# A change to a kernel

A Trainium2 kernel in raw Bass. Each change is traced through the code before it is run; then its result is given, and at the end why.

## The inputs

From the reference program:

~~~python
D_MODEL = 1024
BATCH = 1
SEQ = 256
DEPTH = 2
CTX_LEN = 256
GRID_W = 64
HEAD_DIM = 64
N_Q_HEADS = 4
N_KV_HEADS = 2
Q_PER_KV = N_Q_HEADS // N_KV_HEADS
Q_W = N_Q_HEADS * HEAD_DIM
KV_W = N_KV_HEADS * HEAD_DIM
FOURIER_GROUPS = 4
FOURIER_GROUP_W = 64
F_W = FOURIER_GROUPS * FOURIER_GROUP_W
N_BRANCH = 4
BRANCH_W = 256
IN_W = 3 * (Q_W + 2 * KV_W) + F_W + N_BRANCH * D_MODEL
Q_BLOCK = 128
WINDOW = 128
NA_KH_MAX = 8
NA_KW = 16
ROPE_THETA = 10000.0
N_EXPERTS = 16
EXPERT_FF = 1024
EC_CAPACITY = 2
N_MOD = 6
DN_ALPHA = (2 * DEPTH) ** 0.25
DN_BETA = (8 * DEPTH) ** -0.25
LN_EPS = 1e-6
RMS_EPS = 1e-6
NEG_INF = -1e30
DEEPNORM_ALPHA = (2 * DEPTH) ** 0.25
DEEPNORM_BETA = (8 * DEPTH) ** -0.25
LN_EPS_2 = 1e-5
CONV_CH = D_MODEL
CONV_WIDTH = 31
SSM_INNER = D_MODEL
SSM_HEAD_DIM = 64
SSM_HEADS = SSM_INNER // SSM_HEAD_DIM
SSM_GROUPS = 2
SSM_HPG = SSM_HEADS // SSM_GROUPS
SSM_STATE = 128
SSM_CONV = 4
SSM_CHUNK = 128
EVEN_MIX = CONV_CH + SSM_INNER
GLA_HEADS = 4
def setup_inputs(seed=0):
    out = dict(first_inputs(seed))
    for name, value in second_inputs(seed + 1).items():
        if name != "x":
            out[name + "_2"] = value
    return out
def setup_inputs(seed=0):
    import zlib
    import numpy as np
    out = dict(_drawn_inputs(seed))
    spreads = {}
    factors = {'ctx': 8.0,
     'c_ctx': 3.891,
     'b_mod': 8.0,
     'qk_gain': 8.0,
     'sink_logit': 64.0,
     'na_rpb': 8.0,
     'even_conv_b_2': 8.0,
     'even_conv_ln_g_2': 8.0,
     'even_conv_ln_b_2': 8.0,
     'even_ssm_conv_b_2': 8.0,
     'even_d_skip_2': 8.0,
     'even_ssm_norm_g_2': 8.0,
     'odd_b_gate_2': 5.736,
     'odd_head_norm_g_2': 25.251}
    for name, (base, spread) in spreads.items():
        noise = np.random.default_rng([zlib.crc32(name.encode()), seed]).standard_normal(out[name].shape)
        drawn = base * np.exp(spread * noise) if base else spread * noise
        out[name] = __import__('jax').numpy.asarray(drawn.astype(out[name].dtype))
    for name, factor in factors.items():
        out[name] = (out[name] * factor).astype(out[name].dtype)
    return out
~~~

## The kernel

This version passes the check below. Parts that the changes do not touch are left out, as marked.

~~~python
from contextlib import ExitStack
import numpy as np
import concourse.bass as bass
from concourse import mybir
F32 = mybir.dt.float32
U32 = mybir.dt.uint32
ALU = mybir.AluOpType
ACT = mybir.ActivationFunctionType
AX = mybir.AxisListType
P = 128
D = 1024
KT = D // P
S = 256
TB = S // P
UNIT = 2048
UC = UNIT // KT
RING = 8
# ... lines 18 to 51 left out
CON, NCON = columns([
# ... lines 53 to 73 left out
def constants():
# ... lines 75 to 94 left out
    fold = lambda m: m.reshape(TB, P, S).transpose(1, 0, 2)
# ... lines 96 to 181 left out
    before, out = 0, []
# ... lines 183 to 186 left out
class Count:
    def __init__(self, engine):
        self.engine, self.n, self.turn, self.per = engine, {}, None, {}
    def at(self, sem, more=1, less=0):
        self.skip(sem, more)
        value = self.n[sem.name] - less
        assert value > 0, sem.name
        per = self.per.get(sem.name, 0)
        return value if self.turn is None or not per else self.turn * per + value
    def skip(self, sem, more):
        self.n[sem.name] = self.n.get(sem.name, 0) + more
# ... lines 198 to 201 left out
        self.count, self.times, self.per = count, times, {s.name: k for s, k in per}
# ... lines 203 to 217 left out
def build(nc, ap, out):
    units = ap["units"]
    n_units = units.shape[0] - PARKED
    with ExitStack() as ctx:
# ... lines 222 to 232 left out
        arena = sb("arena", 21504)
# ... lines 234 to 236 left out
        ps = ctx.enter_context(nc.psum_tensor("ps", [P, 8, 512], F32))
# ... lines 238 to 337 left out
        t1, t2 = part(0, KT, S, of=uflat(u)), part(KT * S, KT, S, of=uflat(u))
        fold, leftover = t2[:, KT - 2:KT, :], small[:, 768:1024]
        mem = h[:, :, S:]
        xq, xk = part(0, KT, S), part(6400, KT, S)
# ... lines 342 to 344 left out
        xo = part(10496, KT, S)
        relu2 = part(0, 4 * KT, S)
        fours = lambda at, of=arena: [part(at + 4 * P * i, 4, P, of=of) for i in range(4)]
        relu2_sums = [fours(8192 + UNIT * q) for q in range(4)]
        weight_sums = [fours(16384 + UNIT * q) for q in range(2)]
        token_sums = fours(CON["headmean"][0], con)
# ... lines 351 to 356 stand in the diff
        gate_token_sums = pairs_of(u)
        gate_weight_sums = [pairs_of(branch), fours(D, slots[:, :, :].rearrange("p a k -> p (a k)"))]
        gq, gk = part(0, 4, S), part(1024, 4, S)
        gv = part(2048, TB, D)
# ... lines 361 to 394 left out
        dve_step, act_step = sem("dve_step"), sem("act_step")
# ... lines 396 to 441 left out
        xo_ready = sem("memory_mix_kept")
# ... lines 443 to 445 left out
        weights_summed = sem("weight_blocks_summed")
        tokens_summed = sem("token_blocks_summed")
# ... lines 448 to 452 left out
        turned = sem("probs_turned")
# ... lines 454 to 467 left out
        def _(sp):
# ... lines 469 to 490 left out
            def fetch(s, released, unit):
                sp.wait_ge(units_used, released)
                sp.dma_start(ring[:, s, :], unit).then_inc(loaded[s], 16)
# ... lines 494 to 498 left out
            for i, (lo, hi) in enumerate(zip(gaps, gaps[1:])):
                more = sum(len(held) for _, held in PARKS[:i])
                rest = lo + (hi - lo) // RING * RING
# ... lines 502 to 579 left out
        def _(pe):
# ... lines 581 to 583 left out
            def unit():
# ... lines 585 to 602 left out
            def claim():
                n = state["product"]
                state["product"] += 1
                if n >= 4:
                    pe.wait_ge(products_taken, at(products_taken))
                return 2 * (n % 4)
# ... lines 609 to 614 left out
            def project(rhs, n, tiles=2, groups=1, arrived=None, middle=None, rests=0):
                g = claim()
                fill(rests, g)
                for q in range(groups):
                    w = unit()
                    for j in range(tiles):
                        for kt in range(KT):
                            if arrived and j == 0:
                                arrived(q * KT + kt)
                            last = nc.tensor.matmul(ps[:, g + j, 0:n], w[:, kt, j * P:(j + 1) * P],
                                                    rhs[:, q * KT + kt, 0:n], start=(q == 0 and kt == 0),
                                                    stop=(q == groups - 1 and kt == KT - 1))
                        if middle and q == groups // 2 and j == 0:
                            middle()
                    last.then_inc(units_used, 1)
            def seven_products(g, x, summed, sums, q=0, groups=1, arrived=None, beside=None, turned=False):
                w = unit()
                s, t = [two(sums[i]) for i in range(4)], [two(summed[i]) for i in range(4)]
                first, second = slice(0, P), slice(P, S)
                products = ((g, 0, two(w[:, 0:4, 0:P]), two(x[:, 0:4, first])),
                            (g, 1, two(w[:, 4:8, 0:P]), two(x[:, 4:8, first])),
                            (g + 1, 3, two(w[:, 4:8, P:UC]), t[3]), (g + 1, 0, s[0], t[0]), (g, 2, s[1], t[1]),
                            (g + 1, 1, s[2], t[2]), (g + 1, 2, s[3], two(x[:, 4:8, second])))
                for i, (bank, place, lhsT, rhs) in enumerate(products):
                    if arrived and i < 2:
                        arrived(8 * q + 4 * i + 3)
                    if beside and i == 2:
                        beside()
                    if turned:
                        lhsT, rhs = rhs, lhsT
                    if i == 2 and (groups == 1 or arrived):
                        pe.wait_ge(tokens_summed, at(tokens_summed, 0 if groups == 1 else 1))
                    if i == 3:
                        pe.wait_ge(weights_summed, at(weights_summed))
                    for k in range(4):
                        last = nc.tensor.matmul(ps[:, bank, place * P:(place + 1) * P], lhsT[:, k // 2, k % 2, :],
                                                rhs[:, k // 2, k % 2, :],
                                                start=(q == 0 and k == 0 and i in (0, 2)), stop=(q == groups - 1 and k == 3 and i in (4, 6)))
                last.then_inc(units_used, 1)
# ... lines 654 to 659 left out
            def squares(sq, n, g):
                for kt in range(KT):
                    if kt % 2 == 0:
                        pe.wait_ge(squares_ready, at(squares_ready))
                    last = nc.tensor.matmul(ps[:, g + 1, 0:n], mean, sq[:, kt, 0:n],
# ... lines 665 to 667 left out
            def shift_sum(folded, n, g):
                pe.wait_ge(part_folded, at(part_folded))
                nc.tensor.matmul(ps[:, g, 0:n], mean, folded[:, 0, 0:n], start=True, stop=True).then_inc(shift_summed, 1)
            def rest_and_squares(x, sq, rest, n, g):
                pe.wait_ge(rest_folded, at(rest_folded))
                nc.tensor.matmul(ps[:, g, 0:n], mean, rest[:, 0:n], start=True, stop=False)
                pe.wait_ge(squares_folded, at(squares_folded))
                nc.tensor.matmul(ps[:, g + 1, 0:n], mean, sq[:, 0, 0:n], start=True, stop=False)
# ... lines 676 to 680 left out
                for kt in (KT - 2, KT - 1):
                    last = nc.tensor.matmul(ps[:, g + 1, 0:n], mean, sq[:, kt, 0:n], start=False, stop=(kt == KT - 1))
                last.then_inc(squares_summed, 1)
            def normed_tile(kt):
                if kt < NORM_ACT:
                    pe.wait_ge(normed, at(normed))
                else:
                    pe.wait_ge(tail_normed, at(tail_normed))
# ... lines 689 to 697 stand in the diff
                count.skip(products_taken, 1)
                if between:
                    between()
                rest_and_squares(x, sq, rest, n, g)
                if after:
                    after()
            def modulation(s):
                w = [unit(), unit()]
# ... lines 706 to 725 left out
            g = claim()
# ... lines 727 to 738 left out
            state["unit"] += 1
            def keys_and_values():
                w = unit()
                g = claim()
# ... lines 743 to 752 left out
            def prepare(l, T):
                if l:
                    project(u, T, arrived=modulated)
# ... lines 756 to 764 left out
                g = claim()
                g2 = claim()
# ... lines 767 to 799 left out
            def mix_branches(l, T):
# ... lines 801 to 821 left out
                def turn(i, j):
# ... lines 823 to 832 left out
                    last.then_inc(turned, 1)
# ... lines 834 to 860 left out
                for chunk in range(16):
# ... lines 862 to 864 left out
                    sevens = l == 1 and chunk > 0
# ... lines 866 to 907 left out
            def layer(l):
# ... lines 909 to 934 left out
                project_and_normalize(merged[l], u, sq1, T, gated, gated[:, 1, :], after=shift_and_values,
                                      between=lambda: pe.wait_ge(memory_loaded, 16 * (l + 1)),
                                      arrived=lambda kt: pe.wait_ge(merged_step, 16 * l + 13 + kt // 2))
# ... lines 938 to 1006 left out
                beside = P // slots
# ... lines 1008 to 1015 left out
                def two_groups(turn):
                    def row_of(w, kt):
                        return w[kt] if isinstance(w, list) else w[:, kt, :]
                    def chunks(bank, lo, lhsT, kept, first):
# ... lines 1020 to 1025 left out
                        last.then_inc(units_used, beside)
# ... lines 1027 to 1040 left out
                    for half in range(TWO_GROUPS):
                        for e4 in range(GROUP):
# ... lines 1043 to 1048 left out
                            else:
                                for up in range(2):
                                    for p in range(pairs):
                                        chunks(2 * up + p, 0, xcur, kept, 4 * up + beside * p)
# ... lines 1053 to 1067 left out
                            else:
                                for p in range(pairs):
                                    chunks(5, p * UC, hid, kept, 8 + beside * p)
# ... lines 1071 to 1076 left out
                def late_units(lo, hi):
                    for n in range(lo, hi):
                        c, j, kt = n // (TB * KT), n // KT % TB, n % KT
                        if j == kt == 0:
                            late_unit["w"] = unit()
# ... lines 1082 to 1094 left out
                g = claim()
# ... lines 1096 to 1115 left out
            def values(g):
                w = unit()
# ... lines 1118 to 1120 left out
                                                start=(kt == 0), stop=(kt == KT - 1))
                last.then_inc(units_used, 1)
            def first_values():
                values(claim())
# ... lines 1125 to 1130 stand in the diff
                    pe.wait_ge(products_taken, n - 1)
                    count.skip(products_taken, 1)
# ... lines 1133 to 1138 stand in the diff
                            if c == 0 and j == 0:
                                normed_tile(kt)
                            last = nc.tensor.matmul(ps[:, g + j, 0:S], w[:, kt, j * P:(j + 1) * P], h[:, kt, 0:S],
                                                    start=(kt == 0), stop=(kt == KT - 1))
                    last.then_inc(units_used, 1)
                def scores(c):
# ... lines 1145 to 1149 left out
                    for b in range(TB):
                        for j in range(2):
                            last = nc.tensor.matmul(ps[:, score + c % 2, b * S:(b + 1) * S],
                                                    xq[:, 2 * c + j, b * P:(b + 1) * P], xk[:, 2 * c + j, :],
# ... lines 1154 to 1162 left out
                mixes = (own[1], own[1] + 1, score, score + 1)
# ... lines 1164 to 1185 left out
                pe.wait_ge(values_back, 16 * 3 * (l + 1))
                mix(0)
                turn(2)
                mix(1)
# ... lines 1190 to 1196 stand in the diff
                count.skip(tokens_summed, 1)
                for c in range(1, 16):
                    seven_products(claim(), h, token_sums, weight_sums[state["unit"] % 2])
                kept = at(squares_kept, 16) - 16
                g = 2 * (state["product"] % 4)
                for c in range(3):
                    own = claim()
                    for q in range(4):
                        seven_products(own, relu2[:, KT * q:KT * (q + 1), :], relu2_sums[q], weight_sums[state["unit"] % 2],
                                       q, 4, None if c else lambda kt: pe.wait_ge(squares_kept, kept + kt // 2 + 1))
                        if c == 2 and q == 0:
                            shift_sum(fold, S, g)
                project(relu2, S, groups=4)
                state["product"] += 1
                count.skip(products_taken, 1)
                rest_and_squares(t1, t2, leftover, S, g)
            def even_mixer():
                g = claim()
# ... lines 1215 to 1219 left out
                for c in range(4):
# ... lines 1221 to 1224 left out
                    if c == 1:
                        g = claim()
# ... lines 1227 to 1237 left out
                for b in range(TB):
                    g = claim()
# ... lines 1240 to 1244 left out
                bank = claim()
# ... lines 1246 to 1329 left out
            def odd_mixer():
# ... lines 1331 to 1339 left out
                def sevens(turned=False):
# ... lines 1341 to 1405 left out
                project_and_normalize(go, t1, t2, S, fold, leftover, after=first_keys, arrived=lambda kt: pe.wait_ge(go_ready, kt + 1))
# ... lines 1407 to 1414 left out
        def _(act):
            count = Count(act)
            at = count.at
            def link(instruction):
                instruction.then_inc(act_step, 1)
                act.wait_ge(act_step, at(act_step))
# ... lines 1421 to 1431 left out
            def normalize(x, sq, n, tiles, gain, shift, eps, table=None):
                load_log_exp()
                g = 2 * (state["product"] % 4)
                for kt in range(0, KT, 2):
                    act.wait_ge(centred, at(centred))
                    A(sq[:, kt:kt + 2, 0:n], x[:, kt:kt + 2, 0:n], ACT.Square).then_inc(squares_ready, 1)
# ... lines 1438 to 1449 left out
            def shifted_normalize(x, sq, n, tiles, gain, shift, eps):
                load_log_exp()
                g = 2 * (state["product"] % 4)
                for kt in range(0, KT, 2):
                    act.wait_ge(centred, at(centred))
                    A(sq[:, kt:kt + 2, 0:n], x[:, kt:kt + 2, 0:n], ACT.Square).then_inc(squares_ready, 1)
                act.wait_ge(shift_left, at(shift_left))
                A(sq[:, KT - 3, 0:n], ps[:, g, 0:n], ACT.Square).then_inc(rest_squared, 1)
# ... lines 1458 to 1490 left out
            def mix_branches(l, T):
# ... lines 1492 to 1508 left out
                def copies(i):
# ... lines 1510 to 1514 left out
                    for j in range(2):
                        act.wait_ge(turned, 2 * (before + i) + j + 1)
# ... lines 1517 to 1528 left out
                for chunk in range(16):
# ... lines 1530 to 1550 left out
                    else:
                        exps(chunk)
                        act.wait_ge(units_used, at(units_used))
                        A(blocks[0][:, 7, :], ps[:, gb, 0:P], ACT.Copy).then_inc(first_kept, 1)
# ... lines 1555 to 1560 left out
            def layer(l):
# ... lines 1562 to 1622 left out
                beside = P // slots
                pairs = 4 // beside
                def two_groups():
                    for e8 in range(TWO_GROUPS * GROUP):
# ... lines 1627 to 1631 left out
                        for p in range(pairs):
                            act.wait_ge(units_used, at(units_used, beside))
# ... lines 1634 to 1683 left out
            def even_mixer():
# ... lines 1685 to 1719 left out
                def squares(q):
                    act.wait_ge(dve_to_act, at(dve_to_act))
                    A(t2[:, 4 * q:4 * q + 4, :], mixin[:, KT + 4 * q:KT + 4 * q + 4, :], ACT.Square).then_inc(act_to_pe, 1)
# ... lines 1723 to 1756 left out
            def odd_mixer():
# ... lines 1758 to 1780 left out
                for q in range(2):
                    act.wait_ge(dve_to_act, at(dve_to_act))
                    A(t2[:, 4 * q:4 * q + 4, :], go[:, 4 * q:4 * q + 4, :], ACT.Square).then_inc(act_to_pe, 1)
# ... lines 1784 to 1791 left out
            for l in range(DEPTH):
# ... lines 1793 to 1798 left out
                for c in range(1, 16):
                    r = relu2[:, 2 * c:2 * c + 2, :].rearrange("p a n -> p (a n)")
                    act.wait_ge(units_used, at(units_used))
                    A(blocks[c % 2][:, 7, :], ps[:, 2 * ((state["product"] + c) % 4), 0:P], ACT.Copy).then_inc(first_kept, 1)
# ... lines 1803 to 1809 left out
        def _(dve):
            count = Count(dve)
            at = count.at
            def link(instruction):
                instruction.then_inc(dve_step, 1)
                dve.wait_ge(dve_step, at(dve_step))
# ... lines 1816 to 1822 left out
            def taken(instruction, n=1):
                instruction.then_inc(products_taken, n)
            def wide(x, shape, axis=1):
                return x.unsqueeze(axis).broadcast_to(shape)
            def normalize(x, n, tiles, gain, shift):
                g = product(0)
                dve.wait_ge(pe_to_dve, at(pe_to_dve))
                for kt in range(0, KT, 2):
                    pair = x[:, kt:kt + 2, 0:n]
                    v.tensor_tensor(pair, pair, wide(ps[:, g, 0:n], [P, 2, n]), ALU.subtract).then_inc(centred, 1)
                count.skip(squares_ready, KT // 2)
                dve.wait_ge(inverses_ready, at(inverses_ready))
                for kt in range(0, KT, 2):
                    pair = x[:, kt:kt + 2, 0:n]
                    v.tensor_tensor(pair, pair, wide(rstd[:, 0:n], [P, 2, n]), ALU.mult).then_inc(scaled, 1)
# ... lines 1838 to 1843 left out
            def shifted_normalize(x, sq, n, folded, rest, residual, less_shift, tiles, gain, shift):
# ... lines 1845 to 1851 left out
                v.tensor_tensor(folded[:, 0, 0:n], folded[:, 0, 0:n], folded[:, 1, 0:n], ALU.add).then_inc(part_folded, 1)
                dve.wait_ge(shift_summed, at(shift_summed))
                link(v.tensor_scalar(off, ps[:, g, 0:n], 2.0, None, ALU.mult))
                for c in range(2):
                    v.tensor_tensor(pair[c], pair[c], wide(off, [P, 2, n]), ALU.subtract).then_inc(centred, 1)
                for c in range(2, 4):
                    less_shift(c, wide(off, [P, 2, n]))
# ... lines 1859 to 1861 left out
                v.tensor_tensor(rest[:, 0:n], x[:, 4, 0:n], x[:, 5, 0:n], ALU.add).then_inc(rest_folded, 1)
                for c in range(2):
                    dve.wait_ge(squares_ready, at(squares_ready, 2 - c))
                    link(v.tensor_tensor(sq[:, 0:2, 0:n], sq[:, 0:2, 0:n], sq[:, 2 * c + 2:2 * c + 4, 0:n], ALU.add))
                v.tensor_tensor(sq[:, 0, 0:n], sq[:, 0, 0:n], sq[:, 1, 0:n], ALU.add).then_inc(squares_folded, 1)
# ... lines 1867 to 1869 left out
                def less_rest(c):
                    return v.tensor_tensor(pair[c], pair[c], wide(ps[:, g, 0:n], [P, 2, n]), ALU.subtract)
                def scale(c):
                    v.tensor_tensor(pair[c], pair[c], wide(off, [P, 2, n]), ALU.mult).then_inc(scaled, 1)
                dve.wait_ge(rest_squared, at(rest_squared))
                dve.wait_ge(squares_summed, at(squares_summed))
                v.tensor_tensor(off, ps[:, g + 1, 0:n], sq[:, KT - 3, 0:n], ALU.subtract).then_inc(variances_ready, 1)
# ... lines 1877 to 1888 left out
                taken(mark())
# ... lines 1890 to 1902 left out
            def sum_tokens(x, to):
                b = [[two(x[:, 4 * k:4 * k + 4, n]) for n in halves] for k in range(2)]
                t = [two(to[i]) for i in range(4)]
                link(v.tensor_tensor(t[0], b[0][1], b[0][0], ALU.subtract))
                link(v.tensor_tensor(t[1], b[1][1], t[0], ALU.subtract))
                v.tensor_tensor(t[2], b[1][1], b[0][1], ALU.subtract)
                v.tensor_tensor(t[3], b[1][0], t[1], ALU.subtract).then_inc(tokens_summed, 1)
            def first_weight_sums(n, to):
                w = ring[:, n % RING, :].rearrange("p (k c) -> p k c", c=UC)
                dve.wait_ge(loaded[n % RING], 16 * (n // RING + 1))
                v.tensor_tensor(two(to[0]), two(w[:, 0:4, P:UC]), two(w[:, 4:8, P:UC]), ALU.add).then_inc(dve_step, 1)
                v.tensor_tensor(two(to[2]), two(w[:, 0:4, 0:P]), two(w[:, 0:4, P:UC]), ALU.subtract)
                dve.wait_ge(dve_step, at(dve_step))
            def last_weight_sums(n, to):
                w = ring[:, n % RING, :].rearrange("p (k c) -> p k c", c=UC)
                link(v.tensor_tensor(two(to[1]), two(to[0]), two(w[:, 0:4, 0:P]), ALU.subtract))
                v.tensor_tensor(two(to[3]), two(w[:, 4:8, 0:P]), two(to[1]), ALU.subtract).then_inc(weights_summed, 1)
            def sum_block_weights(n, to):
                first_weight_sums(n, to)
                last_weight_sums(n, to)
            def sum_blocks(g, b):
                link(v.tensor_tensor(b[:, 0:5:4, :], ps[:, g, P:3 * P].rearrange("p (a n) -> p a n", n=P),
                                     wide(b[:, 7, :], [P, 2, P]), ALU.add))
                link(v.tensor_tensor(b[:, 5:7, :], ps[:, g + 1, 0:2 * P].rearrange("p (a n) -> p a n", n=P),
                                     wide(b[:, 4, :], [P, 2, P]), ALU.add))
# ... lines 1928 to 1933 stand in the diff
                        norm_tile(kt)
                    for st in range(streams):
                        last = v.tensor_scalar(u[:, kt, st * S:(st + 1) * S], h[:, kt, st * S:(st + 1) * S],
                                               mod[:, l * 48 + (chunk + 1) * 8 + kt, st:st + 1],
                                               mod[:, l * 48 + chunk * 8 + kt, st:st + 1], ALU.mult, ALU.add)
                    last.then_inc(u_ready, 1)
            def mark():
                state["mark"] = (state["mark"] + 1) % 32
                return v.tensor_copy(tick[:, state["mark"]:state["mark"] + 1], ident[:, 0:1])
            def settle():
                link(mark())
# ... lines 1945 to 1950 left out
            def modulation(s):
                dve.wait_ge(units_used, at(units_used, 2))
                v.tensor_copy(mrow[s % 2], ps[:, s, 0:UC]).then_inc(dve_to_pe, 1)
                to = mod[:, 0:16, :].rearrange("p (q k) s -> p q k s", q=2)[:, :, 2 * s:2 * s + 2, :]
# ... lines 1955 to 1957 left out
                link(v.tensor_tensor(to, sums_[:, 0, :, :, 0:2], wide(b_mod, [P, 2, 2, 2], 3), ALU.add))
                link(v.tensor_tensor(to, to, sums_[:, 1, :, :, 0:2], ALU.add))
# ... lines 1960 to 1965 left out
                if s % 2:
                    state["product"] += 1
                    taken(mark())
# ... lines 1969 to 1985 left out
            def modulation_tiles(n, merges=0):
                for j in range(modulated_tiles["n"], min(modulated_tiles["n"] + n, MOD_TILES)):
                    to = 16 + j
                    scale = 0.25 if to % 48 // KT in (2, 5) else 0.5
# ... lines 1990 to 1992 left out
                    if j < MOD_BOTH:
# ... lines 1994 to 1997 left out
                        v.tensor_tensor_reduce(modulated_tiles["unread"], tile, modulated_tiles["from"][:, 1, :], scale,
                                               V("b_mod")[:, to:to + 1], ALU.mult, ALU.add, mod[:, to, 1:2])\
                            .then_inc(unread_written, 1)
                    v.tensor_tensor_reduce(tile, tile, modulated_tiles["from"][:, 0, :], scale,
                                           V("b_mod")[:, to:to + 1], ALU.mult, ALU.add, mod[:, to, 0:1])\
                        .then_inc(mod_taken, 1)
                modulated_tiles["n"] += n
            def conditions_through():
                dve.wait_ge(conditions_turned, 1)
                link(v.scalar_tensor_tensor(conditions[0], slots[:, 0:2, :], 1.0, conditions[0], ALU.add, ALU.mult))
                mark().then_inc(conditions_ready, 1)
# ... lines 2009 to 2023 left out
            def prepare(l, T):
                ns = T // S
                def beside(place):
# ... lines 2027 to 2034 left out
                mark().then_inc(dve_to_act, 1)
# ... lines 2036 to 2049 left out
                mark().then_inc(variances_ready, 1)
# ... lines 2051 to 2058 left out
                mark().then_inc(dve_to_act, 1)
# ... lines 2060 to 2064 left out
                mark().then_inc(dve_to_pe, 1)
# ... lines 2066 to 2086 left out
            def mix_branches(l, T):
# ... lines 2088 to 2094 left out
                def softmax(i, beside=None):
# ... lines 2096 to 2123 left out
                    v.tensor_tensor(pr, pr, wide(rec[:, q:q + 2], [P, 2, 512 - lo], 2), ALU.mult).then_inc(probs_ready, 1)
# ... lines 2125 to 2148 left out
                for chunk in range(16):
# ... lines 2150 to 2161 left out
                    if l and chunk:
                        dve.wait_ge(units_used, at(units_used))
                        dve.wait_ge(first_kept, at(first_kept))
                        sum_blocks(gb, blocks[0]).then_inc(blocks_ready, 1)
# ... lines 2166 to 2180 left out
            def layer(l):
# ... lines 2182 to 2232 left out
                v.tensor_tensor(lg, lp, wide(peak, [P, TB, ns, E], 3), ALU.subtract).then_inc(dve_to_act, 1)
# ... lines 2234 to 2277 left out
                for st in range(ns):
                    for b in range(TB):
                        sel4 = pick[:, st * TB + b, 0:512].rearrange("p (e n) -> p e n", n=CAP)
                        last = v.tensor_tensor(wpick[:, st * TB + b, :].rearrange("p (e n) -> p e n", n=CAP), sel4,
                                               wide(aff[:, b, st, :], [P, E, CAP], 2), ALU.mult)
# ... lines 2283 to 2296 left out
                beside = P // slots
                pairs = 4 // beside
# ... lines 2299 to 2306 left out
                def two_groups():
                    for e8 in range(TWO_GROUPS * GROUP):
# ... lines 2309 to 2313 left out
                        for p in range(pairs):
                            dve.wait_ge(units_used, at(units_used, beside + (4 if p == 0 else 0)))
# ... lines 2316 to 2320 left out
                        for st in range(ns):
                            for j in range(beside):
                                src = ps[j * slots + CAP * st:j * slots + CAP * (st + 1), 5, 0:pairs * UC]
                                last = v.tensor_copy(y4[half][CAP * e4:CAP * (e4 + 1), st, :]
                                                     .rearrange("p (a j n) -> p a j n", j=beside, n=UC)[:, :, j, :],
# ... lines 2326 to 2338 left out
                for kt in range(KT):
                    add(kt, last_banks[l][kt % 4])
                    if kt % 2:
                        mark().then_inc(residual_ready, 1)
# ... lines 2343 to 2346 left out
            def less_shift(c, off):
                v.scalar_tensor_tensor(t1[:, 2 * c:2 * c + 2, :], h[:, 2 * c:2 * c + 2, 0:S], ALPHA, off,
                                       ALU.mult, ALU.subtract)
            def latent_norm(n, residual):
                shifted_normalize(t1, t2, S, fold, leftover, residual, less_shift, h,
                                  V("ln_g")[:, n * KT:], V("ln_b")[:, n * KT:])
            def add_product(c, y):
                pair = t1[:, 2 * c:2 * c + 2, :]
                if c < 2:
# ... lines 2356 to 2364 stand in the diff
            def memory_attention(l):
                def keep_values(c):
                    g = product()
                    taken(v.tensor_copy(xv[:, :, c * UC:(c + 1) * UC], ps[:, g:g + 2, 0:S]))
                if l:
                    for c in range(1, 2):
                        g = product()
                        taken(v.tensor_copy(xk[:, 2 * c:2 * c + 2, :], ps[:, g:g + 2, 0:S]))
# ... lines 2373 to 2378 stand in the diff
                    product()
# ... lines 2380 to 2386 stand in the diff
                    link(v.tensor_reduce(mx[:, two], ps[:, score + c % 2, :].rearrange("p (a n) -> p a n", n=S),
                                         AX.X, ALU.max))
                    v.tensor_scalar(mx[:, two], mx[:, two], -1.0 / 16, None, ALU.mult).then_inc(dve_to_act, 1)
                    dve.wait_ge(memory_exps, 4 * l + c + 1)
                    link(v.reciprocal(rec[:, two], sums[:, two]))
                    v.tensor_tensor(xp[c], xp[c], wide(rec[:, two], [P, TB, S], 2), ALU.mult).then_inc(dve_to_pe, 1)
# ... lines 2393 to 2399 left out
                softmax(3)
                mixes = (own[1], own[1] + 1, score, score + 1)
                for c in range(4):
                    dve.wait_ge(pe_to_dve, at(pe_to_dve))
# ... lines 2404 to 2410 stand in the diff
                    n = mlp_units[l] + c
                    sum_block_weights(n, weight_sums[n % 2])
                norm_done()
                sum_tokens(h[:, :, 0:S], token_sums)
                sum_weights(1)
                g = product()
                r = relu2[:, 0:2, :]
                taken(v.tensor_scalar(r, ps[:, g:g + 2, 0:S], 0.0, None, ALU.max))
                settle()
                v.tensor_tensor(r, r, r, ALU.mult).then_inc(squares_kept, 1)
                sum_weights(2)
                for c in range(1, 16):
                    g = product()
                    sum_weights(c + 2)
# ... lines 2425 to 2427 left out
                    sum_blocks(g, blocks[c % 2]).then_inc(blocks_ready, 1)
                    taken(mark())
                    if c % 4 == 0 or c == 15:
                        q = c // 4 - 1 if c < 15 else 3
                        dve.wait_ge(squares_kept, kept + 4 * q + 4)
                        sum_tokens(relu2[:, KT * q:KT * (q + 1), :], relu2_sums[q])
                def residual(c):
                    if c == 3:
                        g = product(4)
                        add_product(c, ps[:, g:g + 2, 0:S])
                        taken(mark())
                        return
                    for q in range(4):
                        dve.wait_ge(units_used, at(units_used))
                        if 4 * c + q + 2 < 12:
                            sum_weights(16 + 4 * c + q + 2)
                    g = product(0)
                    link(v.tensor_copy(blocks[0][:, 7, :], ps[:, g, 0:P]))
                    link(sum_blocks(g, blocks[0]))
                    add_product(c, blocks[0][:, 0:4, :].rearrange("p (a b) n -> p a (b n)", b=2))
                    taken(mark())
                latent_norm(3 * l + 2, residual)
            def even_mixer():
# ... lines 2451 to 2454 left out
                taken(v.tensor_scalar(dtv, ps[0:16, g, 0:S], V("dt_bias")[0:16, :], None, ALU.add))
# ... lines 2456 to 2488 left out
                for c in range(4):
# ... lines 2490 to 2495 left out
                    mark().then_inc(sig_taken, 1)
# ... lines 2497 to 2506 left out
                for c in range(6):
# ... lines 2508 to 2520 left out
                    mark().then_inc(xbc_convolved, 1)
# ... lines 2522 to 2525 left out
                for c in range(4):
# ... lines 2527 to 2531 left out
                    mark().then_inc(sig_taken, 1)
                    if c < 3:
                        convolve(7)
                for b in range(TB):
                    g = product(0)
                    dve.wait_ge(pe_to_dve, at(pe_to_dve))
                    taken(v.tensor_tensor(xdt[:, b, :].rearrange("p (h n) -> p h n", n=HD),
                                          ps[:, g:g + 2, :].rearrange("p a (h n) -> p (a h) n", n=HD),
                                          wide(dtT[:, b * 16:(b + 1) * 16], [P, 16, HD], 2), ALU.mult))
                g = product(0)
                dve.wait_ge(pe_to_dve, at(pe_to_dve))
                for lo in (0, S):
                    v.tensor_tensor(cb[:, :, lo:lo + P], ps[:, g:g + 2, lo:lo + P], wide(C("causal"), [P, 2, P]), ALU.mult)
                taken(v.tensor_copy(cb[:, :, P:S], ps[:, g:g + 2, P:S]))
# ... lines 2546 to 2559 left out
                mark().then_inc(dve_to_act, 1)
                for p in range(KT):
                    dve.wait_ge(decay_ready, p + 1)
                    v.tensor_tensor(decay[p % 2], decay[p % 2], wide(cb[:, p // 4, :], [P, 2, 384]), ALU.mult)\
# ... lines 2564 to 2584 left out
                mark().then_inc(residual_ready, KT // 2)
# ... lines 2586 to 2592 left out
                def residual(c):
                    dve.wait_ge(units_used, at(units_used))
                    add_product(c, ps[:, outs[c], :].rearrange("p (a n) -> p a n", n=S))
                latent_norm(0, residual)
            def odd_mixer():
                norm_done()
                def sum_unit(c):
                    if c < 12:
                        sum_block_weights(odd_units + c, odd_weight_sums[c % 2])
                sum_tokens(h[:, :, 0:S], token_sums)
# ... lines 2603 to 2605 left out
                v.tensor_copy(low, ps[:, g, 0:S]).then_inc(dve_to_pe, 1)
                taken(mark())
                sum_unit(2)
                def keep(to):
                    g = product()
# ... lines 2611 to 2629 stand in the diff
                dve.wait_ge(pe_to_dve, at(pe_to_dve))
                link(v.tensor_tensor(logg, ps[:, g:g + 2, :].rearrange("p a (b n) -> p (a b) n", n=S),
                                     wide(V("b_gate"), [P, 4, S], 2), ALU.add))
                taken(mark())
# ... lines 2634 to 2659 left out
                taken(v.tensor_copy(kendT, ps[:, g:g + 2, :].rearrange("p b (h n) -> p (b h) n", n=P)))
# ... lines 2661 to 2664 left out
                masked = wide(C("chunked").bitcast(U32), [P, 4, P])
# ... lines 2666 to 2668 left out
                taken(mark())
                def keep_gate(c):
                    g = product()
                    b = blocks[c % 2]
                    link(v.tensor_copy(b[:, 7, :], ps[:, g, 0:P]))
                    sum_blocks(g, b).then_inc(blocks_ready, 1)
                    taken(mark())
# ... lines 2676 to 2679 left out
                    mark().then_inc(sig_taken, 1)
                for c in range(3):
# ... lines 2682 to 2692 left out
                    taken(mark())
                    settle()
                    keep_gate(c)
                for q in range(2):
                    g = product(0)
                    dve.wait_ge(pe_to_dve, at(pe_to_dve))
                    taken(v.tensor_copy(go[:, 4 * q:4 * q + 4, :], ps[:, g:g + 2, :].rearrange("p a (b n) -> p (a b) n", n=S)))
                    mark().then_inc(dve_to_act, 1)
# ... lines 2701 to 2746 left out
~~~

## The check

Each version is built for the chip and then run in the instruction-level simulator with its race detector on. The run must end, and the outputs must be finite and agree with the reference within bounds. A version can fail by a data race, a semaphore race, a deadlock, NaN or inf, wrong values, a read of memory that it has not written, or a refusal by the build. The simulator fills memory that was never written with NaN and refuses most reads of bytes that still belong to an earlier tile.

## Change 1, to the kernel above

~~~diff
--- before.py
+++ after.py
@@ -351,6 +351,8 @@
         blocks = [part(UC * 4 * q, 8, P, of=slots[:, :, :].rearrange("p a k -> p (a k)")) for q in range(2)]
         mlp_units = [n_units - 90, n_units - 32]
         odd_units = mlp_units[0] + 32
+        query_units = [n - 8 for n in mlp_units]
+        seven_queries, seven_outs = (1, 2, 3), (1, 2)
         odd_weight_sums = [fours(KT * S, uflat(u)), fours(0, uflat(u))]
         gate_units = 8 + 30 + E * EXPERT_UNITS + 2 - sum(len(held) for (layer, _), held in PARKS if layer == 0) + 7
         pairs_of = lambda x: [x[:, 2 * i:2 * i + 2, S:].rearrange("p a (b n) -> p a b n", n=P) for i in range(4)]
@@ -689,9 +691,17 @@
             def skip_norms(n):
                 count.skip(normed, n * NORM_ACT)
                 count.skip(tail_normed, n * (KT - NORM_ACT))
-            def project_and_normalize(rhs, x, sq, n, folded, rest, groups=1, after=None, arrived=None, between=None):
+            def project_and_normalize(rhs, x, sq, n, folded, rest, groups=1, after=None, arrived=None, between=None,
+                                      sevens=()):
                 g = 2 * (state["product"] % 4)
                 for c in range(KT // 2):
+                    if c in sevens:
+                        if c == sevens[0]:
+                            count.skip(tokens_summed, 1)
+                        own = claim()
+                        seven_products(own, rhs, token_sums, weight_sums[state["unit"] % 2],
+                                       beside=(lambda: shift_sum(folded, n, g)) if c == 2 else None)
+                        continue
                     project(rhs, n, groups=groups, arrived=None if c else arrived,
                             middle=(lambda: shift_sum(folded, n, g)) if c == 2 else None)
                 state["product"] += 1
@@ -1125,6 +1135,7 @@
             def memory_attention(l):
                 first = state["product"]
                 own, score, turn_ = [2 * ((first + i) % 4) for i in (0, -1)], 2 * ((first + 1) % 4), 2 * ((first + 2) % 4)
+                assert state["unit"] == query_units[l]
                 def pair():
                     n = state["product"]
                     state["product"] += 1
@@ -1133,6 +1144,11 @@
                     return own[(n - first) % 2]
                 def query(c):
                     g = pair()
+                    if c in seven_queries:
+                        if c == seven_queries[0]:
+                            count.skip(tokens_summed, 1)
+                        seven_products(g, h, token_sums, weight_sums[state["unit"] % 2])
+                        return
                     w = unit()
                     for j in range(2):
                         for kt in range(KT):
@@ -1190,7 +1206,8 @@
                 turn(3)
                 mix(2)
                 mix(3)
-                project_and_normalize(xo, t1, t2, S, fold, leftover, arrived=lambda kt: pe.wait_ge(xo_ready, 4 * l + kt // 2 + 1))
+                project_and_normalize(xo, t1, t2, S, fold, leftover, sevens=seven_outs,
+                                      arrived=lambda kt: pe.wait_ge(xo_ready, 4 * l + kt // 2 + 1))
             def mlp(l):
                 assert state["unit"] == mlp_units[l]
                 project(h, S, arrived=normed_tile, rests=6)
@@ -1928,6 +1945,20 @@
                 v.tensor_tensor(b[:, 1:3, :], b[:, 5:7, :], ps[:, g + 1, 2 * P:4 * P].rearrange("p (a n) -> p a n", n=P),
                                 ALU.add)
                 return v.tensor_tensor(b[:, 3, :], b[:, 6, :], ps[:, g + 1, 0:P], ALU.add)
+            def keep_blocks(g, to, turned=False):
+                b = blocks[0]
+                link(v.tensor_copy(b[:, 7, :], ps[:, g, 0:P]))
+                v.tensor_tensor(to[:, 0, 0:P], b[:, 7, :], ps[:, g, P:2 * P], ALU.add)
+                link(v.tensor_tensor(b[:, 4, :], b[:, 7, :], ps[:, g, 2 * P:3 * P], ALU.add))
+                link(v.tensor_tensor(b[:, 5:7, :], ps[:, g + 1, 0:2 * P].rearrange("p (a n) -> p a n", n=P),
+                                     wide(b[:, 4, :], [P, 2, P]), ALU.add))
+                second, third = to[:, 0, P:], to[:, 1, 0:P]
+                if turned:
+                    second, third = third, second
+                v.tensor_tensor(second, b[:, 5, :], ps[:, g + 1, 2 * P:3 * P], ALU.add)
+                v.tensor_tensor(third, b[:, 6, :], ps[:, g + 1, 3 * P:4 * P], ALU.add)
+                v.tensor_tensor(to[:, 1, P:], b[:, 6, :], ps[:, g + 1, 0:P], ALU.add)
+                taken(mark())
             def modulate(l, chunk, streams):
                 for kt in range(KT):
                     if state["norm"]:
@@ -2356,9 +2387,15 @@
                     v.scalar_tensor_tensor(pair, h[:, 2 * c:2 * c + 2, 0:S], ALPHA, y, ALU.mult, ALU.add)
                 else:
                     v.tensor_tensor(pair, pair, y, ALU.add).then_inc(centred, 1)
-            def residual_norm(n, units_each=1):
+            def residual_norm(n, units_each=1, sevens=()):
                 def residual(c):
                     g = product(units_each)
+                    if c in sevens:
+                        link(v.tensor_copy(blocks[0][:, 7, :], ps[:, g, 0:P]))
+                        link(sum_blocks(g, blocks[0]))
+                        add_product(c, blocks[0][:, 0:4, :].rearrange("p (a b) n -> p a (b n)", b=2))
+                        taken(mark())
+                        return
                     add_product(c, ps[:, g:g + 2, 0:S])
                     taken(mark())
                 latent_norm(n, residual)
@@ -2373,6 +2410,12 @@
                 else:
                     keep_values(0)
                 norm_done()
+                def sum_weights(c):
+                    n = query_units[l] + c
+                    if c % 4 in (seven_outs if c > 3 else seven_queries):
+                        sum_block_weights(n, weight_sums[n % 2])
+                sum_tokens(h[:, :, 0:S], token_sums)
+                sum_weights(1)
                 first = state["product"]
                 own, score, turn_ = [2 * ((first + i) % 4) for i in (0, -1)], 2 * ((first + 1) % 4), 2 * ((first + 2) % 4)
                 def pair():
@@ -2380,7 +2423,12 @@
                     return own[(state["product"] - 1 - first) % 2]
                 def keep_query(c):
                     g = pair()
-                    taken(v.tensor_copy(xq[:, 2 * c:2 * c + 2, :], ps[:, g:g + 2, 0:S]))
+                    if c in seven_queries:
+                        keep_blocks(g, xq[:, 2 * c:2 * c + 2, :])
+                    else:
+                        taken(v.tensor_copy(xq[:, 2 * c:2 * c + 2, :], ps[:, g:g + 2, 0:S]))
+                    if c < 2:
+                        sum_weights(c + 2)
                 def softmax(c):
                     two = slice(2 * c, 2 * c + 2)
                     dve.wait_ge(pe_to_dve, at(pe_to_dve))
@@ -2404,7 +2452,11 @@
                     bank = mixes[c]
                     v.tensor_copy(xo[:, 2 * c:2 * c + 2, :], ps[:, bank, :].rearrange("p (a n) -> p a n", n=S))\
                         .then_inc(xo_ready, 1)
-                residual_norm(3 * l + 1)
+                    if c < 2:
+                        sum_weights(4 + 1 + c)
+                dve.wait_ge(xo_ready, 4 * l + 4)
+                sum_tokens(xo, token_sums)
+                residual_norm(3 * l + 1, sevens=seven_outs)
             def mlp(l):
                 kept = 16 * l
                 def sum_weights(c):
@@ -2611,19 +2663,7 @@
                     taken(v.tensor_copy(to, ps[:, g:g + 2, 0:S]))
                 def keep_sums(c, to, turned=False):
                     g = product()
-                    b = blocks[0]
-                    link(v.tensor_copy(b[:, 7, :], ps[:, g, 0:P]))
-                    v.tensor_tensor(to[:, 0, 0:P], b[:, 7, :], ps[:, g, P:2 * P], ALU.add)
-                    link(v.tensor_tensor(b[:, 4, :], b[:, 7, :], ps[:, g, 2 * P:3 * P], ALU.add))
-                    link(v.tensor_tensor(b[:, 5:7, :], ps[:, g + 1, 0:2 * P].rearrange("p (a n) -> p a n", n=P),
-                                         wide(b[:, 4, :], [P, 2, P]), ALU.add))
-                    second, third = to[:, 0, P:], to[:, 1, 0:P]
-                    if turned:
-                        second, third = third, second
-                    v.tensor_tensor(second, b[:, 5, :], ps[:, g + 1, 2 * P:3 * P], ALU.add)
-                    v.tensor_tensor(third, b[:, 6, :], ps[:, g + 1, 3 * P:4 * P], ALU.add)
-                    v.tensor_tensor(to[:, 1, P:], b[:, 6, :], ps[:, g + 1, 0:P], ALU.add)
-                    taken(mark())
+                    keep_blocks(g, to, turned)
                     sum_unit(c + 2)
                 keep(gq[:, 0:2, :])
                 g = product(0)
~~~

### Trace

1. Hunks, in order.
 - Names: `query_units = [n_units-98, n_units-40]`, `seven_queries = (1,2,3)`, `seven_outs = (1,2)`.
 - PE `project_and_normalize`: listed c go through `seven_products`. Touches banks g and g+1, `token_sums`, `weight_sums`, `tokens_summed`, `weights_summed`.
 - PE `memory_attention`: a unit assert; query 1..3 by sevens into the `own` pairs.
 - PE output projection: `sevens=seven_outs`.
 - DVE `keep_blocks`: the body of the old `keep_sums`, at a wider scope.
 - DVE `residual_norm`: block sums for listed c.
 - DVE `memory_attention`: `sum_weights`, `sum_tokens(h)`, `keep_blocks` into `xq`, sums for output units 5 and 6, `sum_tokens(xo)`.
 - `keep_sums` calls `keep_blocks`.

2. Unit numbers. Memory attention has four queries and four output units. `mlp(l)` asserts `state["unit"] == mlp_units[l]`, so its start is 8 earlier if no other unit lies inside. Could the keys or values lie inside? On DVE they are kept before `first = state["product"]`, and on PE `first` is the opening line, so they are issued before it. The printed lines agree with the assert.

3. Which sum buffer? PE evaluates `weight_sums[state["unit"] % 2]` as an argument, before `w = unit()` inside `seven_products`; `claim()` and `pair()` move only the product number. For query 1 this is parity of `query_units+1`. DVE has `n = query_units[l] + c` and `weight_sums[n % 2]`: the same. For outputs, c = 1 and 2 are n+5 and n+6. In `sum_weights`, 5%4=1 and 6%4=2 are both in `seven_outs`. Queries 1, 2, 3 are in `seven_queries`. All five are summed once.

4. Is a sum buffer overwritten early? The buffers alternate as A: unit 1, B: unit 2, A: unit 3, A: unit 5, B: unit 6. Unit 3 is summed after `keep_query(1)`, which waits for query 1's last matmul. Unit 2 goes to the other buffer. Units 5 and 6 are summed in the mix loop, after all queries were kept. mlp unit 1 is `query_units+9`, buffer A, and comes after `residual_norm` took output 1. Closed.

5. `weights_summed`. DVE increments in order 1, 2, 3, 5, 6 and PE consumes in that order through `at(weights_summed)`. All increments come from DVE's `last_weight_sums`, so no other source can meet a wait. In `odd_mixer` the sums and waits are untouched; `keep_sums` still calls `sum_unit(c + 2)`.

6. `tokens_summed`. With groups==1 the wait is `at(tokens_summed, 0)`, which adds nothing; `count.skip(tokens_summed, 1)` precedes the first seven of each set. DVE increments once for `h` and once for `xo`. Query 1, 2, 3 wait for the same value, outputs 1 and 2 for the next, and mlp's own skip for the one after. Equal on both sides.

7. Are the token sums replaced while read? `sum_tokens(xo, token_sums)` comes after the mix loop, and `keep_query(3)` waited for query 3. mlp's `sum_tokens(h...)` comes after output 2 was taken. `sum_tokens(xo)` itself reads what DVE wrote, and `dve.wait_ge(xo_ready, 4 * l + 4)` stands before it. `sum_tokens(h)` stands after `norm_done()`, the same position as in mlp.

8. `token_sums` lies in `con` from `headmean`. Does memory attention 0 now destroy a constant still needed? mlp 0 already destroys these bytes next, and memory attention 1 runs after that. The code between is memory attention, whose second pass lives with overwritten bytes. The even mixer's `causal` readers are DVE operations earlier in order. No printed reader remains.

9. Deadlock in the queries. DVE: token sums, weights 1, keep 0, weights 2, keep 1, weights 3. PE query 1 needs weights 1; query 2 needs weights 2, which needs only query 0; query 3 needs weights 3, which needs only query 1. `loaded` for unit n needs unit n-8 released: unit query+3 needs query-5. None waits on its own consumer.

10. Deadlock in the outputs. At c == 2, `beside` runs `shift_sum`, waiting on `part_folded`. DVE reaches that after residual 0 and 1, which need PE outputs 0 and 1; output 1 needs weights 5 and the `xo` sums, both already issued. Weights 6 were summed in the mix loop. The chain ends.

11. PSUM. A seven fills both 512-column banks, where the plain query used 0:S. `own` pairs: `pair()` waits `products_taken >= n-1`, so product n-2 in that pair is taken. Query 1 uses the pair of product first-1 and waits for `first` takings, which include it. Outputs use first+4..first+7, that is own[0], score, turn_, own[1]. Output 0's `arrived` waits `xo_ready` up to 4l+4, so the copies out of `mixes` (own[1] and score banks) finished before output 1 writes the score pair. `turn_` banks were consumed before the last mix. `shift_sum` writes bank g of output 0, not the pair of output 2 (g+4). The start flags are on i 0 and i 2, one per bank; later groups find cleared bits in disjoint columns and overwrite, as the Trainium skill on PSUM describes.

12. Is x ready for the first two products, before the token wait? Query 0 ran `normed_tile(kt)` for all eight kt; output 0 waited for all `xo`. PE is in order. Closed.

13. `keep_blocks` arithmetic. b5 and b6 add b4 to places 0 and 1 of bank g+1; `to[:,0,P:]` takes place 2, `to[:,1,0:P]` place 3, `to[:,1,P:]` place 0. `sum_blocks` gives b1, b2, b3 the same. Untransposed order matches. `taken(mark())` follows the final writes on DVE, so PE's score reads of `xq` are covered. Reads of b7, b4, b5:7 each follow a `link`.

14. `residual_norm` with sevens: copy linked, `sum_blocks` linked, then `add_product` reads blocks 0..3 as [P,2,S]. c==1 forms t1; c==2 adds and increments `centred`. `product(units_each)` waits one unit, and `seven_products` increments one. Banks are released by `mark` after the last read.

15. Arena overlap. `weight_sums` hold 16384..20480. `xq` 0..2048, `xk` 6400..8448, `xo` 10496..12544 are clear of it. The three lines that follow `xk` (values and probabilities) are left out. Room for 4352 columns lies at 2048..6400, and exactly 2048 at 8448..10496, so nothing printed forces them above 16384. `blocks[0]` is in `slots`; other memory-attention use of `slots` is not printed. Preceding mixer readers of the arena are behind DVE's waits for their last products.

16. Numerics: the seven-product form is already used for the mlp and the odd mixer; five more products add rounding of the same kind.

17. Forecast: the riskiest new access is the reuse of `token_sums` for `xo` after `h`, closed by the `product` wait in `keep_query(3)` and `dve.wait_ge(xo_ready, 4 * l + 4)`. The residual doubt is the unprinted placement of probability buffers. No printed line gives a fault, so a pass is expected.

Verdict before the run: it passes the check (chance of passing: 79 in 100).

### Result

The version passed the check. It also gave the right result on a Trainium2 chip.

## Why change 1 passed

A near version failed with a data race:

~~~text
RaceCondition: Single-core race (core 0)
READ(arena) without proper synchronization with prior op WRITE(arena) which is DVE instruction #2017, but this READ is only synchronized with DVE instructions through #2016.
Prior Instruction I-16771 : DVE TensorTensor wait:S[unit_loaded_7]>=960 out=[dt.float32@arena_set+18432:[[21504, 128], [1, 512]]] in=[dt.float32@ring_set+14464:[[16384, 128], [256, 4], [1, 128]], dt.float32@ring_set+15488:[[16384, 128], [256, 4], [1, 128]]] op=AluOpType.add  update:S[dve_step]++1
[cut]
~~~

From that version to this one:

~~~diff
--- before.py
+++ after.py
@@ -2428,5 +2428,6 @@
                     else:
                         taken(v.tensor_copy(xq[:, 2 * c:2 * c + 2, :], ps[:, g:g + 2, 0:S]))
-                    sum_weights(c + 2)
+                    if c < 2:
+                        sum_weights(c + 2)
                 def softmax(c):
                     two = slice(2 * c, 2 * c + 2)
~~~

Weight sums have the easiest miscount: every sum must match one `seven_products` wait. The filter `c % 4 in (seven_outs if c > 3 else seven_queries)` admits 5, so `if c < 2` in `keep_query` limits the calls there to units 2 and 3; unit 1 is summed before, 5 and 6 in the mix loop. That makes five increments for five waits.

Without the guard, `keep_query(2)` asks for unit 4, which is filtered out, but `keep_query(3)` sums unit 5 a first time: six increments for five waits. The outputs stay covered by `tokens_summed`, raised after the mix loop. The MLP's first seven does not: its `weights_summed` wait is met one increment early.

The message fits. It names the first write of `first_weight_sums`: 18432 = 16384 + 2048 is `weight_sums[1]`, and ring offset 14464 = 7·2048 + 128. The wait for 960 gives unit 59·8 + 7 = 479, an odd unit. The read is covered through #2016, likely the last operation of `sum_tokens`; #2017 likely opens `sum_weights(1)` in `mlp`. The reader is cut off. The deciding rule, from code and message: a wait covers only writes before the increment that meets it.

The trace in hindsight. Step 3 decided it with "All five are summed once", and step 5 matched increments to waits. Step 3 is true but never quotes `if c < 2`, the line that makes it so. The access step 17 called riskiest, the `token_sums` reuse, is real, but is not where the near version broke. One sentence of step 11 is false, without harm to its conclusion: a seven does not fill both banks. In `products`, bank g gets only places 0, 1 and 2 (384 columns), and only bank g+1 gets all four. Step 8 leans on left-out readers of `con`, step 15 on the unprinted arena placement and on other uses of `slots`, step 14 on the hidden body of `product`, step 16 on a guess about rounding. The simulator pass settles those for the simulator; the chip run gave the right result.

To carry over. When precomputed sums for a later phase share a counting semaphore with an earlier one, list every call of the summing helper with its argument through its filter, and check that increments equal waits, including those in the next phase.
